# A change to a kernel

A Trainium2 kernel in raw Bass for eight cores. Each change is traced through the code before it is run; then its result is given, and at the end why.

## The inputs

From the reference program:

~~~python
D_MODEL = 1024
BATCH = 8
SEQ = 4096
DEPTH = 4
CHUNK = 64
N_MIXERS = 2
SSM_GROUP = 16
SSM_GROUPS = D_MODEL // SSM_GROUP
SSM_STATE = 64
DT_MIN = 1e-3
DT_MAX = 1e-1
POOL_WINDOWS = (2, 4, 8, 16)
POOL_GROUP = D_MODEL // len(POOL_WINDOWS)
D_FF = ((8 * D_MODEL // 3 + 127) // 128) * 128
N_EXPERTS = 8
TOP_K = 2
D_FF_EXPERT = 7 * D_MODEL // 2
N_EVEN = (DEPTH + 1) // 2
N_ODD = DEPTH // 2
EPS = 1e-6
kernel_name = 'hybrid_s5_pool_moe_adaln'
def setup_inputs(seed: int = 0) -> dict:
    key = jax.random.key(seed)
    ks = jax.random.split(key, 29)
    f32 = jnp.float32
    D = D_MODEL
    G, P, H = SSM_GROUPS, SSM_STATE, SSM_GROUP
    def nrm(k, shape, s):
        return jax.random.normal(k, shape, f32) * s
    n_idx = jnp.arange(P, dtype=f32)
    return {
        'x': nrm(ks[0], (BATCH, SEQ, D), 1.0),
        'c': nrm(ks[1], (BATCH, D), 1.0),
        'ada_w': nrm(ks[2], (DEPTH, D, 6 * D), 0.5 * D ** -0.5),
        'ada_b': nrm(ks[3], (DEPTH, 6 * D), 0.02),
        'norm_g': 1.0 + nrm(ks[4], (DEPTH, 2, D), 0.02),
        'ssm_in': nrm(ks[5], (N_EVEN, D, D), D ** -0.5),
        'ssm_log_dt': jax.random.uniform(ks[6], (N_EVEN, G), f32, math.log(DT_MIN), math.log(DT_MAX)),
        'ssm_lam_re': -0.5 + nrm(ks[7], (N_EVEN, G, P), 0.01),
        'ssm_lam_im': math.pi * n_idx + nrm(ks[8], (N_EVEN, G, P), 0.01),
        'ssm_b_re': nrm(ks[9], (N_EVEN, G, P, H), (2 * H) ** -0.5),
        'ssm_b_im': nrm(ks[10], (N_EVEN, G, P, H), (2 * H) ** -0.5),
        'ssm_c_re': nrm(ks[11], (N_EVEN, G, H, P), (2 * P) ** -0.5),
        'ssm_c_im': nrm(ks[12], (N_EVEN, G, H, P), (2 * P) ** -0.5),
        'ssm_d': nrm(ks[13], (N_EVEN, G, H), 1.0),
        'ssm_glu': nrm(ks[14], (N_EVEN, D, D), D ** -0.5),
        'ssm_out': nrm(ks[15], (N_EVEN, D, D), D ** -0.5),
        'pool_in': nrm(ks[16], (N_ODD, D, D), D ** -0.5),
        'pool_mix': nrm(ks[17], (N_ODD, len(POOL_WINDOWS), POOL_GROUP, POOL_GROUP), POOL_GROUP ** -0.5),
        'pool_scale': 1.0 + nrm(ks[18], (N_ODD, D), 0.1),
        'pool_out': nrm(ks[19], (N_ODD, D, D), D ** -0.5),
        'ffn_w1': nrm(ks[20], (N_EVEN, D, D_FF), D ** -0.5),
        'ffn_w3': nrm(ks[21], (N_EVEN, D, D_FF), D ** -0.5),
        'ffn_w2': nrm(ks[22], (N_EVEN, D_FF, D), D_FF ** -0.5),
        'router_w': nrm(ks[23], (N_ODD, D, N_EXPERTS), D ** -0.5),
        'router_b': nrm(ks[24], (N_ODD, N_EXPERTS), 0.01),
        'moe_w1': nrm(ks[25], (N_ODD, N_EXPERTS, D, D_FF_EXPERT), D ** -0.5),
        'moe_w3': nrm(ks[26], (N_ODD, N_EXPERTS, D, D_FF_EXPERT), D ** -0.5),
        'moe_w2': nrm(ks[27], (N_ODD, N_EXPERTS, D_FF_EXPERT, D), D_FF_EXPERT ** -0.5),
        'final_g': 1.0 + nrm(ks[28], (D,), 0.02),
    }
~~~

## The kernel

This version passes the check below. Parts that the changes do not touch are left out, as marked.

~~~python
# ... lines 1 to 3 stand in the diff
import concourse.bass as bass
import concourse.mybir as mybir
# ... lines 6 to 11 stand in the diff
SEQ = 4096
NB = 8
KC = 8
DEPTH = 4
DFF = 2816
# ... lines 17 to 22 stand in the diff
ENGS = ("pe", "dve", "act", "pool", "sp")
SAME_ENGINE_SYNC = True
DMA_RING = 8
SEM_CHUNK = 24000
class _Op:
    __slots__ = ("eng", "fn", "deps", "dma", "idx", "qidx", "waits")
class Prog:
# ... lines 30 to 36 left out
    def op(self, eng, fn, reads=(), writes=(), dma=False):
        o = _Op()
        o.eng = eng
        o.fn = fn
        o.dma = dma
        deps = set()
        for k in reads:
            w = self.last_w.get(k)
            if w is not None:
                deps.add(w)
        for k in writes:
            w = self.last_w.get(k)
            if w is not None:
                deps.add(w)
            for r in self.readers.get(k, ()):
                deps.add(r)
        oid = len(self.ops)
        o.deps = deps
        o.idx = self.eng_count[eng]
        self.eng_count[eng] += 1
        if dma:
            o.qidx = self.dma_count[eng]
            self.dma_count[eng] += 1
        else:
            o.qidx = -1
        self.ops.append(o)
        for k in writes:
            self.last_w[k] = oid
            self.readers[k] = []
        for k in reads:
            if k in writes:
                continue
            self.readers.setdefault(k, []).append(oid)
        return oid
    def barrier(self):
        lasts = {}
        dma_recent = {}
        for i, o in enumerate(self.ops):
            if o.dma:
                dma_recent.setdefault(o.eng, []).append(i)
            else:
                lasts[o.eng] = i
        deps = set(lasts.values())
        for e, lst in dma_recent.items():
            deps.update(lst[-DMA_RING:])
        for e in ENGS:
            o = _Op()
            o.eng = e
            o.fn = None
            o.dma = False
            o.deps = set(deps)
            o.idx = self.eng_count[e]
            self.eng_count[e] += 1
            o.qidx = -1
            self.ops.append(o)
        self.last_w = {}
        self.readers = {}
    def emit(self, stack):
# ... lines 95 to 153 left out
        for e in ENGS:
            k = (nsig[e] + SEM_CHUNK - 1) // SEM_CHUNK
            eng_sems[e] = [stack.enter_context(nc.semaphore(f"s_{e}_{c}")) for c in range(k)]
        ring = {}
        for e in ENGS:
            if self.dma_count[e] > 0:
                ring[e] = [stack.enter_context(nc.semaphore(f"r_{e}_{c}")) for c in range(DMA_RING)]
# ... lines 161 to 165 left out
        def sem_wait(h, kind, j):
# ... lines 167 to 172 left out
        def emit_engine(e, h):
            for i, o in enumerate(ops):
                if o.eng != e:
                    continue
                for kind, j in o.waits:
                    sem_wait(h, kind, j)
                    self.stats[e][1] += 1
                if o.dma and o.qidx >= DMA_RING:
                    sem_wait(h, "dma", dma_ids[e][o.qidx - DMA_RING])
# ... lines 182 to 186 left out
                ins = o.fn(h)
                self.stats[e][0] += 1
                if o.dma:
                    ins.then_inc(ring[e][o.qidx % DMA_RING], 16)
                elif i in sig:
                    sn = sig[i]
                    ins.then_inc(eng_sems[e][sn // SEM_CHUNK], 1)
            if self.dma_count[e] > 0:
                for pj in dma_ids[e][-DMA_RING:]:
                    sem_wait(h, "dma", pj)
        return emit_engine
class Arena:
    def __init__(self, ap):
        self.ap = ap
        self.n = ap.shape[1]
        self.o = 0
    def reset(self):
        self.o = 0
    def f32(self, *shape):
        n = int(np.prod(shape))
        assert self.o + n <= self.n, ("arena overflow", self.o, n, self.n)
        v = self.ap[:, self.o:self.o + n]
        self.o += n
        if len(shape) == 2:
            v = v.rearrange("p (a b) -> p a b", a=shape[0])
        elif len(shape) == 3:
            v = v.rearrange("p (a b c) -> p a b c", a=shape[0], b=shape[1])
        return v
    def bf16(self, *shape):
        n = int(np.prod(shape))
        assert n % 2 == 0
        assert self.o + n // 2 <= self.n, ("arena overflow", self.o, n, self.n)
        v = self.ap[:, self.o:self.o + n // 2].bitcast(BF16)
        self.o += n // 2
        if len(shape) == 2:
            v = v.rearrange("p (a b) -> p a b", a=shape[0])
        elif len(shape) == 3:
            v = v.rearrange("p (a b c) -> p a b c", a=shape[0], b=shape[1])
        return v
class Ctx:
    pass
def mm_acc(e, out, pairs):
    n = len(pairs)
    ins = None
    for i, (l, r) in enumerate(pairs):
        ins = e.matmul(out, lhsT=l, rhs=r, start=(i == 0), stop=(i == n - 1))
    return ins
def norm_mod(P, C, xt, xkey, h, hkey, gs, sh, bufs, tag, ncols, ps, pskey, h32=None, tmptag=None):
    sqb, tmp, rs = bufs
    if tmptag is None:
        tmptag = tag
    P.op("act", lambda e: e.activation(out=sqb, in_=xt, func=AF.Square), reads=[xkey], writes=[(tag, "sq")])
    P.op("pe", lambda e: mm_acc(e, ps[:, 0:ncols], [(C.ones_bf, sqb[:, k, :]) for k in range(KC)]),
         reads=[(tag, "sq")], writes=[pskey])
    P.op("act", lambda e: e.activation(out=rs, in_=ps[:, 0:ncols], func=AF.Sqrt, bias=C.eps_col, scale=1.0 / D),
         reads=[pskey], writes=[(tag, "rs")])
    P.op("dve", lambda e: e.reciprocal(out=rs, in_=rs), reads=[(tag, "rs")], writes=[(tag, "rs")])
    for k in range(KC):
        P.op("dve", lambda e, k=k: e.scalar_tensor_tensor(out=tmp[:, k, :], in0=xt[:, k, :], scalar=gs[:, k:k + 1],
                                                          in1=rs, op0=ALU.mult, op1=ALU.mult),
             reads=[xkey, (tag, "rs")], writes=[(tmptag, "tmp", k)])
        if h32 is not None:
            P.op("act", lambda e, k=k: e.activation(out=h32[:, k, :], in_=tmp[:, k, :], func=AF.Identity,
                                                    bias=sh[:, k:k + 1], scale=1.0),
                 reads=[(tmptag, "tmp", k)], writes=[(tmptag, "h32", k)])
            P.op("act", lambda e, k=k: e.copy(out=h[:, k, :], in_=h32[:, k, :]),
                 reads=[(tmptag, "h32", k)], writes=[(hkey, k)])
        else:
            P.op("act", lambda e, k=k: e.activation(out=h[:, k, :], in_=tmp[:, k, :], func=AF.Identity,
                                                    bias=sh[:, k:k + 1], scale=1.0),
                 reads=[(tmptag, "tmp", k)], writes=[(hkey, k)])
# ... lines 258 to 264 left out
def xview(ap):
    return ap.rearrange("(kc p) t -> p kc t", p=128)
def adaln_group(P, C, layer, gq, awb, key, psm):
    src = C.d_adaw[layer].rearrange("(kc p) n -> p kc n", p=128)[:, :, gq * 512:(gq + 1) * 512]
    P.op("pool", lambda e: e.dma_start(out=awb, in_=src), writes=[key], dma=True)
    def f(e):
        ins = None
        for jj in range(4):
            col = gq * 4 + jj
            for k in range(KC):
                ins = e.matmul(psm[:, col:col + 1], lhsT=awb[:, k, jj * 128:(jj + 1) * 128],
                               rhs=C.cndb[:, k:k + 1], start=(k == 0), stop=(k == KC - 1))
        return ins
# ... lines 278 to 287 left out
def phase_prologue(P, C, A):
# ... lines 289 to 303 left out
    P.barrier()
# ... lines 305 to 313 left out
def phase_s5(P, C, A, li, src, dst, sid, did):
    nc = C.nc
    j = li // 2
    T = 512
    NT = SEQ // T
# ... lines 319 to 353 left out
    for tt in range(NT):
# ... lines 355 to 357 left out
    CH = 1024
    mark = A.o
# ... lines 360 to 365 left out
        sl = slice(cc * CH, (cc + 1) * CH)
# ... lines 367 to 416 left out
    P.barrier()
    A.o = mark
    xt = A.f32(KC, T)
    tmp = A.f32(KC, T)
    sqb = A.bf16(KC, T)
    rs = A.f32(T)
# ... lines 423 to 441 left out
    p1 = A.f32(T)
    p2 = A.f32(T)
    sg = A.f32(T)
    PS = C.PS
    gs = C.gs[:, li, 0, :]
    sh = C.mod[:, li * 48 + 0: li * 48 + 8]
    g1 = C.mod[:, li * 48 + 16: li * 48 + 24]
    sv = xview(src)
    dv = xview(dst)
# ... lines 451 to 523 left out
        pb = 1 + (m % 2)
# ... lines 525 to 530 left out
        pb = 1 + (m % 2)
# ... lines 532 to 566 left out
    P.barrier()
def phase_ffn(P, C, A, li, src, dst, sid, did):
    j = li // 2
    T = 256
    NT = SEQ // T
# ... lines 572 to 577 left out
    v2 = C.d_ffn_w2[j].rearrange("(fc p) n -> p fc n", p=128)
    for f0 in range(0, NFC, 4):
        f1 = min(NFC, f0 + 4)
        P.op("pool", lambda e, f0=f0, f1=f1: e.dma_start(out=w2[:, f0:f1, :], in_=v2[:, f0:f1, :]), writes=[("w2", f0)], dma=True)
    P.barrier()
    xt = [A.f32(KC, T) for _ in range(2)]
    sqb = [A.bf16(KC, T) for _ in range(2)]
    rs = [A.f32(T) for _ in range(2)]
    h = [A.bf16(KC, T) for _ in range(2)]
    tmp = A.f32(KC, T)
    a = A.bf16(NFC, T)
    sg = [A.f32(T) for _ in range(2)]
    awb = A.bf16(KC, 512)
    PS = C.PS
    gs = C.gs[:, li, 1, :]
    sh = C.mod[:, li * 48 + 24: li * 48 + 32]
    g2 = C.mod[:, li * 48 + 40: li * 48 + 48]
    sv = xview(src)
    dv = xview(dst)
# ... lines 597 to 599 left out
        xk = ("xt", bb)
# ... lines 601 to 607 left out
        for fc in range(NFC):
# ... lines 609 to 626 left out
    P.barrier()
def phase_pool(P, C, A, li, src, dst, sid, did):
    j = li // 2
    T = 512
    NT = SEQ // T
# ... lines 632 to 643 left out
    P.barrier()
    xt = [A.f32(KC, T) for _ in range(2)]
    sqb = [A.bf16(KC, T) for _ in range(2)]
    rs = [A.f32(T) for _ in range(2)]
    h = [A.bf16(KC, T) for _ in range(2)]
    dm = [A.bf16(KC, T) for _ in range(2)]
    tmp = A.f32(KC, T)
# ... lines 651 to 658 left out
    PS = C.PS
    gs = C.gs[:, li, 0, :]
    sh = C.mod[:, li * 48 + 0: li * 48 + 8]
    g1 = C.mod[:, li * 48 + 16: li * 48 + 24]
    sv = xview(src)
    dv = xview(dst)
    W = (2, 4, 8, 16)
    nxt = li + 1
    for t in range(NT):
        bb = t % 2
        xk = ("xt", bb)
# ... lines 670 to 677 left out
        for m in range(KC):
            pb = 1 + (m % 2)
# ... lines 680 to 691 left out
            while sh_ < wsz:
                nb = bufs[bi]
# ... lines 694 to 714 left out
        for wgi in range(4):
            for mo in range(2):
                m = 2 * wgi + mo
                pb = 3 + (m % 2)
                P.op("pe", lambda e, wgi=wgi, mo=mo, pb=pb, bb=bb: mm_acc(e, PS[pb], [(wmix[:, wgi, ki, mo * 128:(mo + 1) * 128], dm[bb][:, 2 * wgi + ki, :])
                                                                                    for ki in range(2)]),
                     reads=[("dm", bb, 2 * wgi), ("dm", bb, 2 * wgi + 1)], writes=[("ps", pb)])
                P.op("act", lambda e, m=m, pb=pb: e.activation(out=zb[:, m, :], in_=PS[pb], func=AF.Identity, scale=psc[:, m:m + 1]),
                     reads=[("ps", pb)], writes=[("zb", m)])
        for m in range(KC):
            pb = 5 + (m % 2)
            P.op("pe", lambda e, m=m, pb=pb: mm_acc(e, PS[pb], [(w_out[:, k, m * 128:(m + 1) * 128], zb[:, k, :]) for k in range(KC)]),
                 reads=[("zb", k) for k in range(KC)], writes=[("ps", pb)])
            P.op("dve", lambda e, m=m, pb=pb, bb=bb: e.scalar_tensor_tensor(out=xt[bb][:, m, :], in0=PS[pb], scalar=g1[:, m:m + 1], in1=xt[bb][:, m, :],
                                                                          op0=ALU.mult, op1=ALU.add),
# ... lines 730 to 903 stand in the diff
    A.reset()
    xt = [A.f32(KC, T) for _ in range(2)]
    sqb = A.bf16(KC, T)
    rs = A.f32(T)
    PS = C.PS
    sv = xview(src)
    dv = xview(dst)
    for t in range(NT):
        xb = xt[t % 2]
        xk = ("xt", t % 2)
        P.op("sp", lambda e, t=t, xb=xb: e.dma_start(out=xb, in_=sv[:, :, t * T:(t + 1) * T]), reads=[(sid, t)], writes=[xk], dma=True)
        if do_norm:
            P.op("act", lambda e, xb=xb: e.activation(out=sqb, in_=xb, func=AF.Square), reads=[xk], writes=["sq"])
# ... lines 917 to 924 left out
    P.barrier()
def build_program(n_phases=8):
    nc = bass.Bass("TRN2", target_bir_lowering=False)
    C = Ctx()
    C.nc = nc
    def din(name, shape):
        return nc.dram_tensor(name, list(shape), F32, kind="ExternalInput").ap()
    d_x = din("xT", (D, SEQ))
    C.d_cond = din("condT", (128, KC))
    C.d_adaw = din("ada_w", (DEPTH, D, 6 * D))
    C.d_adab = din("adab", (128, DEPTH * 48))
    C.d_ng = din("ng", (128, DEPTH, 2, KC))
    C.d_fing = din("fing", (128, KC))
    C.d_ssm_in = din("ssm_in", (2, D, D))
    C.d_ssm_glu = din("ssm_glu", (2, D, D))
    C.d_ssm_out = din("ssm_out", (2, D, D))
    C.d_ssm_pq = din("ssm_pq", (2, 128, 3, 32))
    C.d_ssm_d = din("ssm_dT", (2, 128, KC))
    C.d_ssm_row = din("ssm_row", (2, 3, 128, 4096))
    C.d_ssm_bt = din("ssm_bt", (2, 2, 128, 4096))
    C.d_ssm_ct = din("ssm_ct", (2, 2, 128, 4096))
    C.d_pool_in = din("pool_in", (2, D, D))
    C.d_pool_mix = din("pool_mix", (2, 4, 256, 256))
    C.d_pool_scale = din("pool_scaleT", (2, 128, KC))
    C.d_pool_out = din("pool_out", (2, D, D))
    C.d_ffn_w1 = din("ffn_w1", (2, D, DFF))
    C.d_ffn_w3 = din("ffn_w3", (2, D, DFF))
    C.d_ffn_w2 = din("ffn_w2", (2, DFF, D))
    C.d_router_w = din("router_wT", (2, 128, KC, NE))
    C.d_router_b = din("router_bb", (2, 128, NE))
    C.d_moe_w1 = din("moe_w1", (2, NE, D, DFE))
    C.d_moe_w3 = din("moe_w3", (2, NE, D, DFE))
    C.d_moe_w2 = din("moe_w2", (2, NE, DFE, D))
# ... lines 958 to 963 stand in the diff
    with ExitStack() as st:
        P = Prog(nc)
        sb = lambda name, shape, dt=F32: st.enter_context(nc.sbuf_tensor(name, list(shape), dt))
        C.ones_bf = sb("ones_bf", (128, 128), BF16)[:]
        C.eps_col = sb("eps_col", (128, 1))[:]
        C.halfpi_col = sb("halfpi", (128, 1))[:]
# ... lines 970 to 975 stand in the diff
        C.ng = sb("ng_sb", (128, DEPTH, 2, KC))[:]
        C.gs = sb("gs_sb", (128, DEPTH, 2, KC))[:]
        C.fing = sb("fing_sb", (128, KC))[:]
        C.cndb = sb("cndb", (128, KC), BF16)[:]
        arena = sb("arena", (128, 50 * 1024 + 512))[:]
        A = Arena(arena)
# ... lines 982 to 987 stand in the diff
        phase_prologue(P, C, A)
        seqs = []
        for li in range(DEPTH):
            seqs.append(("mix", li))
            seqs.append(("ffn", li))
        seqs = seqs[:n_phases]
        cur, cur_id = d_x, "xin"
        nxt = [(xa, "xa"), (xb, "xb")]
        for pi, (kind, li) in enumerate(seqs):
            dstap, dst_id = nxt[pi % 2]
            if kind == "mix":
# ... lines 999 to 1012 left out
        with nc.Block() as block:
            @block.tensor
            def _(e):
                emit("pe", e)
            @block.vector
            def _(e):
                emit("dve", e)
            @block.scalar
            def _(e):
                emit("act", e)
            @block.gpsimd
            def _(e):
                emit("pool", e)
            @block.sync
            def _(e):
                emit("sp", e)
        C.stats = P.stats
# ... lines 1030 to 1032 left out
def prepare_inputs(inp, cores):
    f = lambda a: np.ascontiguousarray(np.asarray(a, np.float32))
    shared = {}
# ... lines 1036 to 1046 left out
        shared[k] = f(inp[k])
# ... lines 1048 to 1076 left out
    shared["ssm_row"] = row
    shared["ssm_bt"] = bt
    shared["ssm_ct"] = ct
    shared["ssm_dT"] = dT
    shared["pool_scaleT"] = np.stack([_colT(inp["pool_scale"][j]) for j in range(2)])
    shared["router_wT"] = np.ascontiguousarray(
        np.stack([f(inp["router_w"][j]).reshape(KC, 128, NE).transpose(1, 0, 2) for j in range(2)]))
    shared["router_bb"] = np.ascontiguousarray(
        np.stack([np.broadcast_to(f(inp["router_b"][j])[None, :], (128, NE)) for j in range(2)]))
    inv0 = np.zeros((128, 4, 512), np.float32)
    tpos = np.arange(1, 513, dtype=np.float32)
    for wg, w in enumerate((2, 4, 8, 16)):
# ... lines 1089 to 1094 stand in the diff
    c = np.asarray(inp["c"], np.float32)
    for b in cores:
        m = dict(shared)
        m["xT"] = np.ascontiguousarray(x[b].T)
        m["condT"] = _colT(c[b])
        maps.append(m)
    return maps
# ... lines 1102 to 1110 left out
~~~

## The check

Each version is built for the chip and then run in the instruction-level simulator with its race detector on. The run must end, and the outputs must be finite and agree with the reference within bounds. A version can fail by a data race, a semaphore race, a deadlock, NaN or inf, wrong values, a read of memory that it has not written, or a refusal by the build. The simulator fills memory that was never written with NaN and refuses most reads of bytes that still belong to an earlier tile. The race detector takes semaphore waits and drains, with what follows from them, as order. Queue order serves between TensorE's matmuls and transposes, except in the row-tile case below; on another engine it does not order a compute instruction's write after an earlier compute instruction's read, whatever the distance. It also counts as data races, when nothing orders them, two engines on one PSUM bank and 32-partition quadrant, reads included; two matmuls from different row tiles of one tiling mode into one bank and quadrant; and two Pool instructions in which different Q7 cores both read or both write the same 16 partitions, the cores being counted from each operand's start partition. A wait on an engine's compute instruction covers its earlier compute instructions. Most reads of SBUF or PSUM bytes last written under another tensor's name are refused, padding included.

## Change 1, to the kernel above

~~~diff
--- before.py
+++ after.py
@@ -1,3 +1,4 @@
+import itertools
 import math
 import numpy as np
 from contextlib import ExitStack
@@ -6,6 +7,7 @@
 from concourse.bass_utils import run_bass_kernel_spmd
 F32 = mybir.dt.float32
 BF16 = mybir.dt.bfloat16
+I32 = mybir.dt.int32
 ALU = mybir.AluOpType
 AF = mybir.ActivationFunctionType
 D = 1024
@@ -17,6 +19,7 @@
 NFC = DFF // 128
 NE = 8
 DFE = 3584
+NBLK = (SEQ * 2 + NE * 511) // 512
 EPS = 1e-6
 MAG = 12582912.0
 TWO_PI = 2.0 * math.pi
@@ -730,174 +733,275 @@
                  reads=[("ps", pb), xk], writes=[xk])
         P.op("sp", lambda e, t=t, bb=bb: e.dma_start(out=dv[:, :, t * T:(t + 1) * T], in_=xt[bb]), reads=[xk], writes=[(did, t)], dma=True)
     P.barrier()
+def routing_tables(P, C, A, j, L, NB_BLK, BS):
+    ge = A.f32(NE, 32)
+    R = A.f32(NE, 32)
+    cmp_ = A.f32(NE, 32)
+    selb = A.bf16(NE, 32)
+    f1 = A.f32(NE, 32)
+    f2 = A.f32(NE, 32)
+    tot = A.f32(NE, 32)
+    cs = A.f32(NE, 32)
+    seg = A.f32(NE, 32)
+    utri = A.bf16(128)
+    red = A.f32(32)
+    v1 = A.f32(32)
+    dd = A.f32(32)
+    nb = A.f32(NE)
+    nbt = A.f32(NE)
+    en = A.f32(NE)
+    off = A.f32(NE)
+    one8 = A.f32(NE)
+    ib = A.f32(NB_BLK)
+    eb = A.f32(NB_BLK)
+    ebt = A.f32(NB_BLK)
+    offc = A.f32(NB_BLK, 9)
+    cc9 = A.f32(NB_BLK, 9)
+    fl = lambda a: a.rearrange("p a b -> p (a b)")
+    P.op("sp", lambda e: e.dma_start(out=fl(seg), in_=C.d_seg), writes=["seg"], dma=True)
+    P.op("pool", lambda e: e.dma_start(out=utri, in_=C.d_utri), writes=["utri"], dma=True)
+    P.op("sp", lambda e: e.dma_start(out=ib, in_=C.d_iotab[:, 0:NB_BLK]), writes=["ib"], dma=True)
+    P.op("sp", lambda e: e.dma_start(out=fl(cc9), in_=C.d_cc9), writes=["cc9"], dma=True)
+    P.op("dve", lambda e: e.memset(one8, 1.0), writes=["one8"])
+    P.op("dve", lambda e: e.memset(R, 0.0), writes=["R"])
+    P.op("dve", lambda e: e.memset(eb, 0.0), writes=["eb"])
+    Lk = [("L", i) for i in range(32)]
+    for k in range(NE):
+        if k > 0:
+            P.op("dve", lambda e, k=k: e.tensor_tensor(out=ge[:, 0:k, :], in0=L[:, k:k + 1, :].to_broadcast([128, k, 32]),
+                                                       in1=L[:, 0:k, :], op=ALU.is_gt), reads=Lk, writes=["ge0"])
+            P.op("dve", lambda e, k=k: e.tensor_tensor(out=R[:, 0:k, :], in0=R[:, 0:k, :], in1=ge[:, 0:k, :], op=ALU.add),
+                 reads=["ge0", "R"], writes=["R"])
+        if k < NE - 1:
+            P.op("dve", lambda e, k=k: e.tensor_tensor(out=cmp_[:, k + 1:NE, :], in0=L[:, k:k + 1, :].to_broadcast([128, NE - 1 - k, 32]),
+                                                       in1=L[:, k + 1:NE, :], op=ALU.is_ge), reads=Lk, writes=["ge1"])
+            P.op("dve", lambda e, k=k: e.tensor_tensor(out=R[:, k + 1:NE, :], in0=R[:, k + 1:NE, :], in1=cmp_[:, k + 1:NE, :], op=ALU.add),
+                 reads=["ge1", "R"], writes=["R"])
+    P.op("dve", lambda e: e.tensor_scalar(out=fl(f1), in0=fl(R), scalar1=0.5, scalar2=None, op0=ALU.is_lt), reads=["R"], writes=["f1"])
+    P.op("dve", lambda e: e.tensor_scalar(out=fl(ge), in0=fl(R), scalar1=1.5, scalar2=None, op0=ALU.is_lt),
+         reads=["R"], writes=["ge0", "sel"])
+    P.op("dve", lambda e: e.tensor_tensor(out=fl(f2), in0=fl(ge), in1=fl(f1), op=ALU.subtract), reads=["sel", "f1"], writes=["f2"])
+    P.op("dve", lambda e: e.tensor_copy(out=fl(selb), in_=fl(ge)), reads=["sel"], writes=["selb"])
+    pm = lambda a: a.rearrange("p e i -> p i e")
+    AX = mybir.AxisListType.X
+    P.op("dve", lambda e: e.tensor_tensor(out=fl(R), in0=fl(L), in1=fl(f1), op=ALU.mult), reads=["f1"] + Lk, writes=["R"])
+    P.op("dve", lambda e: e.reduce_sum(out=v1, in_=pm(R), axis=AX), reads=["R"], writes=["v1"])
+    P.op("dve", lambda e: e.tensor_tensor(out=fl(cmp_), in0=fl(L), in1=fl(f2), op=ALU.mult), reads=["f2"] + Lk, writes=["ge1"])
+    P.op("dve", lambda e: e.reduce_sum(out=red, in_=pm(cmp_), axis=AX), reads=["ge1"], writes=["red"])
+    P.op("dve", lambda e: e.tensor_tensor(out=dd, in0=v1, in1=red, op=ALU.subtract), reads=["v1", "red"], writes=["dd"])
+    P.op("act", lambda e: e.activation(out=C.g1w, in_=dd, func=AF.Sigmoid), reads=["dd"], writes=["g1w"])
+    P.op("act", lambda e: e.activation(out=C.g2w, in_=dd, func=AF.Sigmoid, scale=-1.0), reads=["dd"], writes=["g2w"])
+    P.op("pe", lambda e: e.matmul(C.PS[2][:, 0:256], lhsT=utri, rhs=fl(selb), start=True, stop=True), reads=["utri", "selb"], writes=[("ps", 2)])
+    P.op("pe", lambda e: e.matmul(C.PS[3][:, 0:256], lhsT=C.ones_bf, rhs=fl(selb), start=True, stop=True), reads=["selb"], writes=[("ps", 3)])
+    P.op("dve", lambda e: e.tensor_copy(out=fl(tot), in_=C.PS[3][:, 0:256]), reads=[("ps", 3)], writes=["tot"])
+    P.op("dve", lambda e: e.tensor_tensor_scan(out=fl(cs), data0=fl(seg), data1=fl(tot), initial=0.0, op0=ALU.mult, op1=ALU.add),
+         reads=["seg", "tot"], writes=["cs"])
+    P.op("dve", lambda e: e.tensor_scalar(out=nb, in0=cs[:, :, 31], scalar1=1.0 / BS, scalar2=(BS - 1.0) / BS - 0.5 + 0.5 / BS,
+                                          op0=ALU.mult, op1=ALU.add), reads=["cs"], writes=["nb"])
+    P.op("dve", lambda e: e.tensor_scalar(out=nbt, in0=nb, scalar1=MAG, scalar2=None, op0=ALU.add), reads=["nb"], writes=["nbt"])
+    P.op("dve", lambda e: e.tensor_scalar(out=nb, in0=nbt, scalar1=MAG, scalar2=None, op0=ALU.subtract), reads=["nbt"], writes=["nb"])
+    P.op("dve", lambda e: e.tensor_tensor_scan(out=en, data0=one8, data1=nb, initial=0.0, op0=ALU.mult, op1=ALU.add),
+         reads=["one8", "nb"], writes=["en"])
+    P.op("dve", lambda e: e.tensor_tensor(out=off, in0=en, in1=nb, op=ALU.subtract), reads=["en", "nb"], writes=["off"])
+    P.op("dve", lambda e: e.tensor_scalar(out=off, in0=off, scalar1=float(BS), scalar2=None, op0=ALU.mult), reads=["off"], writes=["off"])
+    P.op("dve", lambda e: e.tensor_tensor(out=fl(cs), in0=fl(cs), in1=fl(tot), op=ALU.subtract), reads=["cs", "tot"], writes=["cs"])
+    P.op("dve", lambda e: e.tensor_tensor(out=fl(cs), in0=fl(cs), in1=C.PS[2][:, 0:256], op=ALU.add), reads=["cs", ("ps", 2)], writes=["cs"])
+    P.op("dve", lambda e: e.tensor_tensor(out=cs, in0=cs, in1=off.unsqueeze(2).to_broadcast([128, NE, 32]), op=ALU.add),
+         reads=["cs", "off"], writes=["cs"])
+    for fsel, fk, dst, dk in ((f1, "f1", C.sl1, "sl1"), (f2, "f2", C.sl2, "sl2")):
+        P.op("dve", lambda e, fsel=fsel: e.tensor_tensor(out=fl(R), in0=fl(cs), in1=fl(fsel), op=ALU.mult), reads=["cs", fk], writes=["R"])
+        P.op("dve", lambda e: e.reduce_sum(out=red, in_=pm(R), axis=AX), reads=["R"], writes=["red"])
+        P.op("dve", lambda e, dst=dst: e.tensor_copy(out=dst, in_=red), reads=["red"], writes=[dk])
+    for k in range(NE - 1):
+        P.op("dve", lambda e, k=k: e.tensor_scalar(out=ebt, in0=ib, scalar1=en[:, k:k + 1], scalar2=None, op0=ALU.is_gt),
+             reads=["ib", "en"], writes=["ebt"])
+        P.op("dve", lambda e: e.tensor_tensor(out=eb, in0=eb, in1=ebt, op=ALU.add), reads=["eb", "ebt"], writes=["eb"])
+    P.op("dve", lambda e: e.tensor_scalar(out=eb, in0=eb, scalar1=float(D * DFE), scalar2=None, op0=ALU.mult), reads=["eb"], writes=["eb"])
+    P.op("dve", lambda e: e.tensor_tensor(out=offc, in0=cc9, in1=eb.unsqueeze(2).to_broadcast([128, NB_BLK, 9]), op=ALU.add),
+         reads=["cc9", "eb"], writes=["offc"])
+    P.op("dve", lambda e: e.tensor_copy(out=C.offi, in_=fl(offc)), reads=["offc"], writes=["offi"])
+def dyn_load(C, e, dst, view, idx, top):
+    r = e.alloc_register(f"wofs{C.uid()}")
+    e.reg_load(r, C.offi[0:1, idx:idx + 1])
+    v = e.snap(r, donate=True, min_val=0, max_val=top)
+    ins = e.dma_start(out=dst, in_=bass.AP(view.tensor, v + view.offset if view.offset else v, view.ap))
+    e.free_register(r)
+    for x in ins.ins.ins:
+        if isinstance(x, mybir.RegisterAccessPattern):
+            e.free_register(bass.RegisterHandle(x.regref, e.engine))
+    return ins
 def phase_moe(P, C, A, li, src, dst, sid, did, final_out=None):
     j = li // 2
     T = 512
-    HT = 4
-    HN = HT * T
+    NT = SEQ // T
     PS = C.PS
     gs = C.gs[:, li, 1, :]
     sh = C.mod[:, li * 48 + 24: li * 48 + 32]
     g2 = C.mod[:, li * 48 + 40: li * 48 + 48]
     sv = xview(src)
     dv = xview(dst)
+    Xs, Ys = C.Xs, C.Ys
+    A.reset()
+    C.g1w = A.f32(32)
+    C.g2w = A.f32(32)
+    C.sl1 = A.f32(32).bitcast(I32)
+    C.sl2 = A.f32(32).bitcast(I32)
+    C.offi = A.f32(NBLK * 9).bitcast(I32)
+    mark0 = A.o
+    L = A.f32(NE, 32)
+    rw = A.f32(KC, NE)
+    rbb = A.f32(NE)
+    hT = A.bf16(32, D)
+    mark1 = A.o
+    xt = A.f32(KC, T)
+    tmp = A.f32(KC, T)
+    h32 = A.f32(KC, T)
+    hv = A.bf16(KC, T)
+    sqb = A.bf16(KC, T)
+    rs = A.f32(T)
+    P.op("sp", lambda e: e.dma_start(out=rw, in_=C.d_router_w[j]), writes=["rw"], dma=True)
+    P.op("sp", lambda e: e.dma_start(out=rbb, in_=C.d_router_b[j]), writes=["rbb"], dma=True)
+    for t in range(NT):
+        P.op("sp", lambda e, t=t: e.dma_start(out=xt, in_=sv[:, :, t * T:(t + 1) * T]), reads=[(sid, t)], writes=["xt"], dma=True)
+        norm_mod(P, C, xt, "xt", hv, "hv", gs, sh, (sqb, tmp, rs), "nm", T, PS[0], "ps0", h32=h32)
+        for sub in range(4):
+            i = t * 4 + sub
+            P.op("pe", lambda e, sub=sub: mm_acc(e, PS[1][:, 0:NE], [(h32[:, k, sub * 128:(sub + 1) * 128], rw[:, k, :]) for k in range(KC)]),
+                 reads=[("nm", "h32", k) for k in range(KC)] + ["rw"], writes=[("ps", 1)])
+            P.op("dve", lambda e, i=i: e.tensor_tensor(out=L[:, :, i], in0=PS[1][:, 0:NE], in1=rbb, op=ALU.add), reads=[("ps", 1), "rbb"], writes=[("L", i)])
+            pb = 4 + sub
+            pst = PS[pb].bitcast(BF16)
+            def tr(e, sub=sub, pst=pst):
+                ins = None
+                for k in range(KC):
+                    ins = e.transpose(pst[:, k * 128:(k + 1) * 128], hv[:, k, sub * 128:(sub + 1) * 128], C.ident_bf)
+                return ins
+            P.op("pe", tr, reads=[("hv", k) for k in range(KC)], writes=[("ps", pb)])
+            P.op("dve", lambda e, i=i, pst=pst: e.tensor_copy(out=hT[:, i, :], in_=pst), reads=[("ps", pb)], writes=[("hT", i)])
+    A.o = mark1
+    C.d_cc9 = C.d_cc9s[j]
+    routing_tables(P, C, A, j, L, NBLK, T)
+    for i in range(32):
+        for c, sl in ((0, C.sl1), (1, C.sl2)):
+            P.op("pool", lambda e, i=i, sl=sl: e.indirect_dma_start(
+                out=Xs, out_offset=bass.IndirectOffsetOnAxis(ap=sl[:, i:i + 1], axis=0), in_=hT[:, i, :], in_offset=None),
+                reads=[("hT", i), "sl%d" % (c + 1)], writes=[("Xs", c, i)], dma=True)
+    P.barrier()
+    A.o = mark0
+    NW = 3
     FG = 512
     NFG = DFE // FG
-    for half in range(2):
-        A.reset()
-        hH = A.bf16(KC, HN)
-        GW = A.f32(16, NE)
-        rw = A.f32(KC, NE)
-        rbb = A.f32(NE)
-        yacc = A.f32(KC, HN)
-        mark = A.o
-        xt = yacc[:, 0:2, :].rearrange("p a (b c) -> p (a b) c", b=4)
-        tmp = yacc[:, 2:4, :].rearrange("p a (b c) -> p (a b) c", b=4)
-        h32 = yacc[:, 4:6, :].rearrange("p a (b c) -> p (a b) c", b=4)
-        sqb = A.bf16(KC, T)
-        rs = A.f32(T)
-        L = A.f32(NE)
-        L2 = A.f32(NE)
-        eq1 = A.f32(NE)
-        eq2 = A.f32(NE)
-        sm = A.f32(8)
-        P.op("sp", lambda e: e.dma_start(out=rw, in_=C.d_router_w[j]), writes=["rw"], dma=True)
-        P.op("sp", lambda e: e.dma_start(out=rbb, in_=C.d_router_b[j]), writes=["rbb"], dma=True)
-        for tt in range(HT):
-            t = half * HT + tt
-            hv = hH[:, :, tt * T:(tt + 1) * T]
-            P.op("sp", lambda e, t=t: e.dma_start(out=xt, in_=sv[:, :, t * T:(t + 1) * T]), reads=[(sid, t)], writes=["xt"], dma=True)
-            norm_mod(P, C, xt, "xt", hv, ("hH", tt), gs, sh, (sqb, tmp, rs), "nm", T, PS[0], "ps0", h32=h32)
-            for sub in range(4):
-                si = tt * 4 + sub
-                P.op("pe", lambda e, sub=sub: mm_acc(e, PS[1][:, 0:NE], [(h32[:, k, sub * 128:(sub + 1) * 128], rw[:, k, :]) for k in range(KC)]),
-                     reads=[("nm", "h32", k) for k in range(KC)] + ["rw"], writes=[("ps", 1)])
-                P.op("dve", lambda e: e.tensor_tensor(out=L, in0=PS[1][:, 0:NE], in1=rbb, op=ALU.add), reads=[("ps", 1), "rbb"], writes=["L"])
-                P.op("dve", lambda e: e.reduce_max(out=sm[:, 0:1], in_=L, axis=mybir.AxisListType.X), reads=["L"], writes=["m1"])
-                P.op("dve", lambda e: e.tensor_scalar(out=eq1, in0=L, scalar1=sm[:, 0:1], scalar2=None, op0=ALU.is_equal),
-                     reads=["L", "m1"], writes=["eq1"])
-                P.op("dve", lambda e: e.scalar_tensor_tensor(out=L2, in0=eq1, scalar=-1e30, in1=L, op0=ALU.mult, op1=ALU.add),
-                     reads=["eq1", "L"], writes=["L2"])
-                P.op("dve", lambda e: e.reduce_max(out=sm[:, 1:2], in_=L2, axis=mybir.AxisListType.X), reads=["L2"], writes=["m2"])
-                P.op("dve", lambda e: e.tensor_scalar(out=eq2, in0=L2, scalar1=sm[:, 1:2], scalar2=None, op0=ALU.is_equal),
-                     reads=["L2", "m2"], writes=["eq2"])
-                P.op("dve", lambda e: e.tensor_tensor(out=sm[:, 2:3], in0=sm[:, 0:1], in1=sm[:, 1:2], op=ALU.subtract),
-                     reads=["m1", "m2"], writes=["dd"])
-                P.op("act", lambda e: e.activation(out=sm[:, 3:4], in_=sm[:, 2:3], func=AF.Sigmoid), reads=["dd"], writes=["p1"])
-                P.op("act", lambda e: e.activation(out=sm[:, 4:5], in_=sm[:, 2:3], func=AF.Sigmoid, scale=-1.0), reads=["dd"], writes=["p2"])
-                P.op("dve", lambda e: e.tensor_scalar(out=eq1, in0=eq1, scalar1=sm[:, 3:4], scalar2=None, op0=ALU.mult),
-                     reads=["eq1", "p1", "L2"], writes=["eq1"])
-                P.op("dve", lambda e, si=si: e.scalar_tensor_tensor(out=GW[:, si, :], in0=eq2, scalar=sm[:, 4:5], in1=eq1, op0=ALU.mult, op1=ALU.add),
-                     reads=["eq2", "p2", "eq1"], writes=[("GW", si)])
-        P.barrier()
-        A.o = mark
-        NWB = 2
-        w1g = [A.bf16(KC, FG) for _ in range(NWB)]
-        w3g = [A.bf16(KC, FG) for _ in range(NWB)]
-        w2g = [A.bf16(4, D) for _ in range(NWB)]
-        WB = [A.bf16(HN) for _ in range(2)]
-        a = [A.bf16(4, T) for _ in range(2)]
-        sg = [A.f32(T) for _ in range(2)]
-        sgw = [A.f32(T) for _ in range(2)]
-        def pre_expert(ex):
-            wb = WB[ex % 2]
-            wbk = ("WB", ex % 2)
-            for c4 in range(4):
-                def f(e, c4=c4):
-                    ins = None
-                    for s4 in range(4):
-                        si = c4 * 4 + s4
-                        ins = e.matmul(PS[0][:, s4 * 128:(s4 + 1) * 128], lhsT=GW[:, si, ex:ex + 1].to_broadcast([128, 128]),
-                                       rhs=C.ident32, start=True, stop=True)
-                    return ins
-                P.op("pe", f, reads=[("GW", c4 * 4 + s4) for s4 in range(4)], writes=[("ps", 0)])
-                P.op("act", lambda e, c4=c4: e.copy(out=wb[:, c4 * T:(c4 + 1) * T], in_=PS[0]), reads=[("ps", 0)], writes=[wbk])
-        def pre_fg(ex, fg, b):
-            f0 = fg * FG
-            v1 = C.d_moe_w1[j][ex].rearrange("(kc p) n -> p kc n", p=128)[:, :, f0:f0 + FG]
-            v3 = C.d_moe_w3[j][ex].rearrange("(kc p) n -> p kc n", p=128)[:, :, f0:f0 + FG]
-            v2 = C.d_moe_w2[j][ex][f0:f0 + FG, :].rearrange("(fc p) n -> p fc n", p=128)
-            P.op("pool", lambda e: e.dma_start(out=w1g[b], in_=v1), writes=[("w1g", b)], dma=True)
-            P.op("pool", lambda e: e.dma_start(out=w3g[b], in_=v3), writes=[("w3g", b)], dma=True)
-            P.op("pool", lambda e: e.dma_start(out=w2g[b], in_=v2), writes=[("w2g", b)], dma=True)
-        def stage1_fc(ex, tt, b, ab, fc):
-            wb = WB[ex % 2]
-            wbk = ("WB", ex % 2)
-            pg = 2 * (fc % 2)
-            pu = pg + 1
-            sb = fc % 2
-            P.op("pe", lambda e: mm_acc(e, PS[pg], [(w1g[b][:, k, fc * 128:(fc + 1) * 128], hH[:, k, tt * T:(tt + 1) * T]) for k in range(KC)]),
-                 reads=[("w1g", b)], writes=[("ps", pg)])
-            P.op("pe", lambda e: mm_acc(e, PS[pu], [(w3g[b][:, k, fc * 128:(fc + 1) * 128], hH[:, k, tt * T:(tt + 1) * T]) for k in range(KC)]),
-                 reads=[("w3g", b)], writes=[("ps", pu)])
-            P.op("act", lambda e: e.activation(out=sg[sb], in_=PS[pg], func=AF.Silu), reads=[("ps", pg)], writes=[("sg", sb)])
-            P.op("dve", lambda e: e.tensor_tensor(out=sgw[sb], in0=sg[sb], in1=wb[:, tt * T:(tt + 1) * T], op=ALU.mult),
-                 reads=[("sg", sb), wbk], writes=[("sgw", sb)])
-            P.op("dve", lambda e: e.tensor_tensor(out=a[ab][:, fc, :], in0=PS[pu], in1=sgw[sb], op=ALU.mult),
-                 reads=[("ps", pu), ("sgw", sb)], writes=[("a", ab, fc)])
-        def stage2(tt, b, ab, first):
-            for m in range(KC):
-                pb = 4 + (m % 4)
-                P.op("pe", lambda e, m=m, pb=pb: mm_acc(e, PS[pb], [(w2g[b][:, fc, m * 128:(m + 1) * 128], a[ab][:, fc, :]) for fc in range(4)]),
-                     reads=[("a", ab, fc) for fc in range(4)] + [("w2g", b)], writes=[("ps", pb)])
-                yv = yacc[:, m, tt * T:(tt + 1) * T]
-                if first:
-                    P.op("dve", lambda e, yv=yv, pb=pb: e.tensor_copy(out=yv, in_=PS[pb]), reads=[("ps", pb)], writes=[("yacc", m, tt)])
+    NFT = DFE // 128
+    XT = [A.bf16(KC, T) for _ in range(2)]
+    w1g = [A.bf16(KC, FG) for _ in range(NW)]
+    w3g = [A.bf16(KC, FG) for _ in range(NW)]
+    w2h = [A.bf16(NFT, 512) for _ in range(2)]
+    a = A.bf16(NFT, T)
+    sg = [A.f32(T) for _ in range(2)]
+    yst = [A.f32(512) for _ in range(4)]
+    v1 = C.d_moe_w1[0][0].rearrange("(kc p) n -> p kc n", p=128)[:, :, 0:FG]
+    v3 = C.d_moe_w3[0][0].rearrange("(kc p) n -> p kc n", p=128)[:, :, 0:FG]
+    v2 = C.d_moe_w2[0][0].rearrange("(fc p) n -> p fc n", p=128)[:, :, 0:512]
+    top = 2 * NE * D * DFE
+    def load_x(b):
+        P.op("sp", lambda e: e.dma_start_transpose(out=XT[b % 2], in_=Xs[b * T:(b + 1) * T, :]), writes=[("XT", b % 2)], dma=True)
+    def load_w13(b, fg, wb):
+        ix = b * 9 + fg
+        P.op("pool", lambda e: dyn_load(C, e, w1g[wb], v1, ix, (2 * NE - 1) * D * DFE + (NFG - 1) * FG), writes=[("w1g", wb)], dma=True)
+        P.op("pool", lambda e: dyn_load(C, e, w3g[wb], v3, ix, (2 * NE - 1) * D * DFE + (NFG - 1) * FG), writes=[("w3g", wb)], dma=True)
+    def load_w2(b, dh):
+        ix = b * 9 + 7 + dh
+        P.op("pool", lambda e: dyn_load(C, e, w2h[dh], v2, ix, (2 * NE - 1) * D * DFE + 512), writes=[("w2h", dh)], dma=True)
+    wc = 0
+    load_x(0)
+    for b in range(NBLK):
+        xT = XT[b % 2]
+        xk = ("XT", b % 2)
+        if b + 1 < NBLK:
+            load_x(b + 1)
+        for fg in range(NFG):
+            wb = wc % NW
+            wc += 1
+            load_w13(b, fg, wb)
+            if fg == NFG - 1:
+                load_w2(b, 0)
+                load_w2(b, 1)
+            for f4 in range(4):
+                fc = fg * 4 + f4
+                pg = 2 * (fc % 2)
+                pu = pg + 1
+                sb = fc % 2
+                P.op("pe", lambda e, wb=wb, f4=f4, pg=pg, xT=xT: mm_acc(e, PS[pg], [(w1g[wb][:, k, f4 * 128:(f4 + 1) * 128], xT[:, k, :]) for k in range(KC)]),
+                     reads=[("w1g", wb), xk], writes=[("ps", pg)])
+                P.op("pe", lambda e, wb=wb, f4=f4, pu=pu, xT=xT: mm_acc(e, PS[pu], [(w3g[wb][:, k, f4 * 128:(f4 + 1) * 128], xT[:, k, :]) for k in range(KC)]),
+                     reads=[("w3g", wb), xk], writes=[("ps", pu)])
+                P.op("act", lambda e, pg=pg, sb=sb: e.activation(out=sg[sb], in_=PS[pg], func=AF.Silu), reads=[("ps", pg)], writes=[("sg", sb)])
+                P.op("dve", lambda e, fc=fc, pu=pu, sb=sb: e.tensor_tensor(out=a[:, fc, :], in0=PS[pu], in1=sg[sb], op=ALU.mult),
+                     reads=[("ps", pu), ("sg", sb)], writes=[("a", fc)])
+        for dh in range(2):
+            for s in range(4):
+                g = dh * 4 + s
+                pb = 4 + g % 4
+                yb = g % 4
+                P.op("pe", lambda e, dh=dh, s=s, pb=pb: mm_acc(e, PS[pb], [(a[:, fc, s * 128:(s + 1) * 128], w2h[dh][:, fc, :]) for fc in range(NFT)]),
+                     reads=[("a", fc) for fc in range(NFT)] + [("w2h", dh)], writes=[("ps", pb)])
+                if g % 2 == 0:
+                    P.op("act", lambda e, pb=pb, yb=yb: e.copy(out=yst[yb], in_=PS[pb]), reads=[("ps", pb)], writes=[("yst", yb)])
                 else:
-                    P.op("dve", lambda e, yv=yv, pb=pb: e.tensor_tensor(out=yv, in0=PS[pb], in1=yv, op=ALU.add),
-                         reads=[("ps", pb), ("yacc", m, tt)], writes=[("yacc", m, tt)])
-        wcount = 0
-        acount = 0
-        pending = None
-        for ex in range(NE):
-            for fg in range(NFG):
-                b = wcount % NWB
-                wcount += 1
-                first = (ex == 0 and fg == 0)
-                for tt in range(HT):
-                    ab = acount % 2
-                    acount += 1
-                    if tt == 0:
-                        if fg == 0:
-                            pre_expert(ex)
-                        pre_fg(ex, fg, b)
-                    stage1_fc(ex, tt, b, ab, 0)
-                    if pending is not None:
-                        stage2(*pending)
-                    for fc in range(1, 4):
-                        stage1_fc(ex, tt, b, ab, fc)
-                    pending = (tt, b, ab, first)
-        stage2(*pending)
-        P.barrier()
-        A.o = mark
-        xt3 = [A.f32(KC, T) for _ in range(2)]
+                    P.op("dve", lambda e, pb=pb, yb=yb: e.tensor_copy(out=yst[yb], in_=PS[pb]), reads=[("ps", pb)], writes=[("yst", yb)])
+                r0 = b * T + s * 128
+                P.op("sp", lambda e, r0=r0, dh=dh, yb=yb: e.dma_start(out=Ys[r0:r0 + 128, dh * 512:(dh + 1) * 512], in_=yst[yb]),
+                     reads=[("yst", yb)], writes=[("Ys", b, g)], dma=True)
+    P.barrier()
+    A.o = mark0
+    xt3 = [A.f32(KC, T) for _ in range(2)]
+    NYB = 4
+    y1 = [A.f32(D) for _ in range(NYB)]
+    y2 = [A.f32(D) for _ in range(NYB)]
+    if final_out is not None:
+        fsq = A.bf16(KC, T)
+        frs = A.f32(T)
+    dvo = xview(final_out) if final_out is not None else dv
+    for t in range(NT):
+        xb = xt3[t % 2]
+        xk = ("xt3", t % 2)
+        P.op("sp", lambda e, t=t, xb=xb: e.dma_start(out=xb, in_=sv[:, :, t * T:(t + 1) * T]), reads=[(sid, t)], writes=[xk], dma=True)
+        for sub in range(4):
+            i = t * 4 + sub
+            yb = i % NYB
+            P.op("pool", lambda e, i=i, yb=yb: e.indirect_dma_start(out=y1[yb], out_offset=None, in_=Ys,
+                                                                    in_offset=bass.IndirectOffsetOnAxis(ap=C.sl1[:, i:i + 1], axis=0)),
+                 writes=[("y1", yb)], dma=True)
+            P.op("pool", lambda e, i=i, yb=yb: e.indirect_dma_start(out=y2[yb], out_offset=None, in_=Ys,
+                                                                    in_offset=bass.IndirectOffsetOnAxis(ap=C.sl2[:, i:i + 1], axis=0)),
+                 writes=[("y2", yb)], dma=True)
+            P.op("dve", lambda e, i=i, yb=yb: e.tensor_scalar(out=y1[yb], in0=y1[yb], scalar1=C.g1w[:, i:i + 1], scalar2=None, op0=ALU.mult),
+                 reads=[("y1", yb)], writes=[("y1", yb)])
+            P.op("dve", lambda e, i=i, yb=yb: e.scalar_tensor_tensor(out=y1[yb], in0=y2[yb], scalar=C.g2w[:, i:i + 1], in1=y1[yb],
+                                                                     op0=ALU.mult, op1=ALU.add),
+                 reads=[("y1", yb), ("y2", yb)], writes=[("y1", yb)])
+        for k in range(KC):
+            def tr(e, k=k):
+                ins = None
+                for sub in range(4):
+                    ins = e.transpose(PS[k][:, sub * 128:(sub + 1) * 128], y1[(t_ * 4 + sub) % NYB][:, k * 128:(k + 1) * 128], C.ident32)
+                return ins
+            t_ = t
+            P.op("pe", tr, reads=[("y1", (t * 4 + sub) % NYB) for sub in range(4)], writes=[("ps", k)])
+            P.op("dve", lambda e, k=k, xb=xb: e.scalar_tensor_tensor(out=xb[:, k, :], in0=PS[k], scalar=g2[:, k:k + 1], in1=xb[:, k, :],
+                                                                     op0=ALU.mult, op1=ALU.add),
+                 reads=[("ps", k), xk], writes=[xk])
         if final_out is not None:
-            fsq = A.bf16(KC, T)
-            frs = A.f32(T)
-        for tt in range(HT):
-            t = half * HT + tt
-            xb = xt3[tt % 2]
-            xk = ("xt3", tt % 2)
-            P.op("sp", lambda e, t=t, xb=xb: e.dma_start(out=xb, in_=sv[:, :, t * T:(t + 1) * T]), reads=[(sid, t)], writes=[xk], dma=True)
-            for m in range(KC):
-                P.op("dve", lambda e, m=m, xb=xb, tt=tt: e.scalar_tensor_tensor(out=xb[:, m, :], in0=yacc[:, m, tt * T:(tt + 1) * T],
-                                                                              scalar=g2[:, m:m + 1], in1=xb[:, m, :], op0=ALU.mult, op1=ALU.add),
-                     reads=[xk, ("yacc", m, tt)], writes=[xk])
-            if final_out is not None:
-                sqk = ("fsq", tt % 2)
-                P.op("act", lambda e, xb=xb: e.activation(out=fsq, in_=xb, func=AF.Square), reads=[xk], writes=["fsq"])
-                P.op("pe", lambda e: mm_acc(e, PS[0], [(C.ones_bf, fsq[:, k, :]) for k in range(KC)]), reads=["fsq"], writes=[("ps", 0)])
-                P.op("act", lambda e: e.activation(out=frs, in_=PS[0], func=AF.Sqrt, bias=C.eps_col, scale=1.0 / D), reads=[("ps", 0)], writes=["frs"])
-                P.op("dve", lambda e: e.reciprocal(out=frs, in_=frs), reads=["frs"], writes=["frs"])
-                for k in range(KC):
-                    P.op("dve", lambda e, k=k, xb=xb: e.scalar_tensor_tensor(out=xb[:, k, :], in0=xb[:, k, :], scalar=C.fing[:, k:k + 1], in1=frs,
-                                                                           op0=ALU.mult, op1=ALU.mult),
-                         reads=[xk, "frs"], writes=[xk])
-                fv = xview(final_out)
-                P.op("sp", lambda e, t=t, xb=xb, fv=fv: e.dma_start(out=fv[:, :, t * T:(t + 1) * T], in_=xb), reads=[xk], writes=[("out", t)], dma=True)
-            else:
-                P.op("sp", lambda e, t=t, xb=xb: e.dma_start(out=dv[:, :, t * T:(t + 1) * T], in_=xb), reads=[xk], writes=[(did, t)], dma=True)
-        P.barrier()
+            P.op("act", lambda e, xb=xb: e.activation(out=fsq, in_=xb, func=AF.Square), reads=[xk], writes=["fsq"])
+            P.op("pe", lambda e: mm_acc(e, PS[0], [(C.ones_bf, fsq[:, k, :]) for k in range(KC)]), reads=["fsq"], writes=[("ps", 0)])
+            P.op("act", lambda e: e.activation(out=frs, in_=PS[0], func=AF.Sqrt, bias=C.eps_col, scale=1.0 / D), reads=[("ps", 0)], writes=["frs"])
+            P.op("dve", lambda e: e.reciprocal(out=frs, in_=frs), reads=["frs"], writes=["frs"])
+            for k in range(KC):
+                P.op("dve", lambda e, k=k, xb=xb: e.scalar_tensor_tensor(out=xb[:, k, :], in0=xb[:, k, :], scalar=C.fing[:, k:k + 1], in1=frs,
+                                                                         op0=ALU.mult, op1=ALU.mult),
+                     reads=[xk, "frs"], writes=[xk])
+        P.op("sp", lambda e, t=t, xb=xb: e.dma_start(out=dvo[:, :, t * T:(t + 1) * T], in_=xb), reads=[xk], writes=[(did, t)], dma=True)
+    P.barrier()
 def phase_final(P, C, A, src, dst, sid, did, do_norm=True):
     T = 512
     NT = SEQ // T
@@ -958,6 +1062,13 @@
     C.d_inv0 = din("inv0", (128, 4, 512))
     d_tloc = din("tloc", (128, 512))
     d_ident = din("ident", (128, 128))
+    C.d_seg = din("seg", (128, 256))
+    C.d_utri = din("utri", (128, 128))
+    C.d_iotab = din("iotab", (128, 64))
+    d_cc9 = din("cc9", (2, 128, NBLK * 9))
+    C.d_cc9s = d_cc9
+    C.Xs = nc.dram_tensor("Xs", [NBLK * 512, D], BF16, kind="Internal").ap()
+    C.Ys = nc.dram_tensor("Ys", [NBLK * 512, D], F32, kind="Internal").ap()
     d_out = nc.dram_tensor("outT", [D, SEQ], F32, kind="ExternalOutput").ap()
     xa = nc.dram_tensor("xa", [D, SEQ], F32, kind="Internal").ap()
     xb = nc.dram_tensor("xb", [D, SEQ], F32, kind="Internal").ap()
@@ -970,6 +1081,9 @@
         C.magp_col = sb("magp", (128, 1))[:]
         C.magn_col = sb("magn", (128, 1))[:]
         C.ident32 = sb("ident32", (128, 128))[:]
+        C.ident_bf = sb("ident_bf", (128, 128), BF16)[:]
+        uid = itertools.count()
+        C.uid = lambda: next(uid)
         C.tloc = sb("tloc_sb", (128, 512))[:]
         C.mod = sb("mod", (128, DEPTH * 48))[:]
         C.adab = sb("adab_sb", (128, DEPTH * 48))[:]
@@ -982,6 +1096,14 @@
         C.PS = [st.enter_context(nc.psum_tensor(f"ps{i}", [128, 512], F32))[:] for i in range(8)]
         P.op("sp", lambda e: e.dma_start(out=C.tloc, in_=d_tloc), writes=["tloc"], dma=True)
         P.op("sp", lambda e: e.dma_start(out=C.ident32, in_=d_ident), writes=["ident"], dma=True)
+        P.op("dve", lambda e: e.tensor_copy(out=C.ident_bf, in_=C.ident32), reads=["ident"], writes=["ident_bf"])
+        zt = A.bf16(D)
+        P.op("dve", lambda e: e.memset(zt, 0.0), writes=["zt"])
+        for z in range(4):
+            zn = NBLK
+            P.op("sp", lambda e, z=z: e.dma_start(out=C.Xs[z * zn * 128:(z + 1) * zn * 128, :].rearrange("(n p) d -> p n d", p=128),
+                                                  in_=zt.unsqueeze(1).to_broadcast([128, zn, D])), reads=["zt"], writes=[("Xz", z)], dma=True)
+        P.barrier()
         P.op("dve", lambda e: e.memset(C.halfpi_col, math.pi / 2.0), writes=["halfpi"])
         P.op("dve", lambda e: e.memset(C.magp_col, MAG), writes=["magp"])
         P.op("dve", lambda e: e.memset(C.magn_col, -MAG), writes=["magn"])
@@ -1089,6 +1211,16 @@
         inv0[:, wg, :] = (1.0 / np.minimum(tpos, float(w)))[None, :]
     shared["inv0"] = inv0
     shared["tloc"] = np.ascontiguousarray(np.broadcast_to(np.arange(512, dtype=np.float32)[None, :], (128, 512)))
+    seg = np.ones((128, NE, 32), np.float32)
+    seg[:, :, 0] = 0.0
+    shared["seg"] = seg.reshape(128, 256)
+    shared["utri"] = np.ascontiguousarray(np.triu(np.ones((128, 128), np.float32), 1))
+    shared["iotab"] = np.ascontiguousarray(np.broadcast_to(np.arange(64, dtype=np.float32)[None, :] + 0.5, (128, 64)))
+    cc9 = np.zeros((2, 128, NBLK, 9), np.float32)
+    for j in range(2):
+        for c in range(9):
+            cc9[j, :, :, c] = float(j * NE * D * DFE + (c * 512 if c < 7 else (c - 7) * 512))
+    shared["cc9"] = cc9.reshape(2, 128, NBLK * 9)
     shared["ident"] = np.eye(128, dtype=np.float32)
     maps = []
     x = np.asarray(inp["x"], np.float32)
~~~

### Trace

1. Diff, in order.
 - Imports: `itertools`, `I32`, and `NBLK = (SEQ*2 + NE*511)//512`.
 - `routing_tables` is new: about twenty arena tiles, DMAs of `seg`, `utri`, `ib` and `cc9`, PSUM banks 2 and 3, outputs `C.g1w`, `C.g2w`, `C.sl1`, `C.sl2`, `C.offi`.
 - `dyn_load` is new: a register offset read from `C.offi`.
 - `phase_moe` is rewritten: router pass with banks 0, 1, 4 to 7, scatter to `Xs`, 23 expert blocks, `Ys`, then gather and combine.
 - `build_program`: new inputs, DRAM `Xs` and `Ys`, `ident_bf`, zero fill of `Xs`, a barrier.
 - `prepare_inputs`: `seg`, `utri`, `iotab`, `cc9`.

2. Block count. 8192 + 4088 = 12280, and 12280 // 512 = 23. The sum of ceil(n_e/512) over eight experts is at most floor(12280/512) = 23, so slots stay below 11776, the row count of `Xs` and `Ys`. `iotab` has 64 columns and 23 are read. Closed.

3. Can the fp32 weight offsets be exact above 2^24? The largest is about 15 × 3670016 + 3072, near 55 million. Every term is a multiple of 512, and 55e6/512 is far below 2^24, so fp32 holds each value exactly. `eb` counts seven comparisons, so it is at most 7. Closed.

4. SBUF total in bytes. The arena is 51712 × 4 = 206848. Beside it stand `ones_bf` 256, `ident32` 512, `ident_bf` 256, `tloc` 2048, `mod` 768, `adab` 768, `ng` 256, `gs` 256, `fing` 32, `cndb` 16 and four single columns. With each small tensor rounded up to 32 bytes that is 5312. The sum is 212160, under about 212,800 by about 650 bytes. It fits.

5. Arena inside the phase. `C.g1w` to `C.sl2` take 128 words and `C.offi` 207, so `mark0` = 335. `L` 256, `rw` 64, `rbb` 8 and `hT` 16384 give `mark1` = 17047. From there `xt` takes 4096 words, then `tmp`, `h32`, `hv`, `sqb`, `rs`, ending at 33943. The expert part ends at 335 + 4096 + 12288 + 14336 + 7168 + 1024 + 2048 = 41295. No overflow.

6. What happens between the router loop and the tables? The lines are `A.o = mark1`, `C.d_cc9 = C.d_cc9s[j]`, `routing_tables(...)`. No `P.barrier()` stands there. The new tiles therefore begin at word 17047, where `xt` lies. Relative to it: `ge` 0, `R` 256, `cmp_` 512, `selb` 768, `f1` 896, `f2` 1152, `tot` 1408, `cs` 1664, `seg` 1920 to 2175, `utri` 2176 to 2239, and the small tiles up to `cc9`, which ends at 2859. All of it is inside the 4096 words of `xt`.

7. Does a key order those accesses? `op` forms dependencies only from names in `last_w` and `readers`. `xt` is under "xt"; the new tiles are under "seg", "utri", "ib", "cc9", "R", "eb". The seg load, `P.op("sp", lambda e: e.dma_start(out=fl(seg), ...), writes=["seg"], dma=True)`, has an empty dependency set in layer 1. The only other wait is the ring rule `o.qidx >= DMA_RING`, which waits for the DMA eight places earlier on that queue. The last `xt` load is t = 7, immediately before `seg` on sp, so the ring does not cover it. The sp queue issues `seg` right behind it.

8. Are two DMAs on one queue ordered? The Trainium skill's DMA page says that descriptors are pipelined, that a later one does not imply an earlier write has finished, and that only the completion semaphore gives order. So the `xt` write of tile 7 (words 1920 to 2175, in chunks 3 and 4) and the `seg` write hit the same bytes with nothing between. The ACT `Square` and the DVE `scalar_tensor_tensor` reads of `xt` are unordered with `seg` too.

9. The pool queue is looser. `utri` is its first DMA in the phase, with no dependency, so after the preceding barrier and the ring wait it may land while tile 0 is still loading. Eight later `xt` loads then write over words 2176 to 2239. DVE's `memset` of `R` follows its own reads of `xt` without a wait either, and queue order does not count for that. The left-out part of `emit` turns dependencies into waits; no dependency exists here to turn.

10. Late binding. Functions run in `emit_engine` at `o.fn(h)`, after all phases have been recorded. `in_=C.d_cc9` is read then, so both MoE layers load `d_cc9s[1]`. The first would take the second layer's expert weights: values would be wrong even without the overlap. The other `C.` names resolve to the same arena offsets in both calls, and `t_` is harmless because (t_*4 + sub) % 4 = sub.

11. Remaining places. Bank 0 has the keys "ps0" and `("ps", 0)`, with barriers between the uses. Transposes write bf16 into banks 4 to 7 and DVE reads them, which is legal. The scatter is followed by a barrier before `load_x`, and `Ys` by one before the gathers. All DMA transposes are on sp, one stream. `xt3` and `y1` are reused under their own keys.

12. Weighing. The build shows no certain refusal in the printed lines. The wrong `cc9` layer would appear in the final comparison. The overlap of `seg`, `utri`, `ib` and `cc9` with `xt` has no wait in the first MoE layer on any schedule, so the race detector should meet it first. The forecast is a data race on the arena bytes after `mark1`.

Verdict before the run: it fails with a data race (chance of passing: 3 in 100).

### Result

The version was refused by the build.

~~~text
AssertionError: DMA transpose output arena starts 28 bytes past a 32-byte boundary of its SBUF partition; it must start on one, or hardware writes part of the output 32 bytes too far, past its end.
  line 1148, in build_program: @block.sync
  line 1150, in _: emit("sp", e)
  line 190, in emit_engine: ins = o.fn(h)
  line 907, in <lambda>: P.op("sp", lambda e: e.dma_start_transpose(out=XT[b % 2], in_=Xs[b * T:(b + 1) * T, :]), writes=[("XT", b % 2)], dma=True)
~~~

## Trying a fix

The message names `XT[b % 2]`, output of `dma_start_transpose`, 28 bytes past a 32-byte boundary. `C.g1w`, `C.g2w`, `C.sl1` and `C.sl2` take 128 words and `C.offi` takes 23 × 9 = 207, so `mark0` = 335, or 1340 bytes: 41 × 32 + 28. `XT` is the first tile after `A.o = mark0`; `XT[1]` lies 8192 bytes on and shares the remainder. The odd `C.offi` set it off. Rounding `mark0` up to eight words aligns both and leaves the 207-word shape of `C.offi` alone. No other printed DMA transposes. The refusal came before any run, so two faults of the trace remain and are mended as well: the unordered overlap with `xt` (steps 6 to 9) needs a barrier, and the late `C.d_cc9` (step 10) needs the call's own `j`.

~~~diff
--- before.py
+++ after.py
@@ -762,5 +762,5 @@
     P.op("pool", lambda e: e.dma_start(out=utri, in_=C.d_utri), writes=["utri"], dma=True)
     P.op("sp", lambda e: e.dma_start(out=ib, in_=C.d_iotab[:, 0:NB_BLK]), writes=["ib"], dma=True)
-    P.op("sp", lambda e: e.dma_start(out=fl(cc9), in_=C.d_cc9), writes=["cc9"], dma=True)
+    P.op("sp", lambda e: e.dma_start(out=fl(cc9), in_=C.d_cc9s[j]), writes=["cc9"], dma=True)
     P.op("dve", lambda e: e.memset(one8, 1.0), writes=["one8"])
     P.op("dve", lambda e: e.memset(R, 0.0), writes=["R"])
@@ -848,5 +848,5 @@
     C.sl2 = A.f32(32).bitcast(I32)
     C.offi = A.f32(NBLK * 9).bitcast(I32)
-    mark0 = A.o
+    mark0 = A.o = (A.o + 7) // 8 * 8
     L = A.f32(NE, 32)
     rw = A.f32(KC, NE)
@@ -880,5 +880,5 @@
             P.op("dve", lambda e, i=i, pst=pst: e.tensor_copy(out=hT[:, i, :], in_=pst), reads=[("ps", pb)], writes=[("hT", i)])
     A.o = mark1
-    C.d_cc9 = C.d_cc9s[j]
+    P.barrier()
     routing_tables(P, C, A, j, L, NBLK, T)
     for i in range(32):
~~~

`mark0` becomes 336 words, 1344 = 42 × 32 bytes, so both `XT` tiles start on a boundary; the expert part ends at 41296 of 51712 words. The barrier puts every access to `xt` before the table loads, and each layer loads its own `cc9`. The added risk is small. What remains is the untested part behind the refusal: the transpose's three-dimensional output, the indirect DMAs into `Xs`, and the register offsets. A pass is likelier than not. Chance of passing: 69 in 100.

The patched version passed the check.

The run confirms that the three edits together pass; it was a simulator run, not one on a chip. It tested no edit alone, so the need for the barrier and for the `C.d_cc9s[j]` edit is not proven by it. The patch cures the refusal and keeps the whole change. That the barrier orders every access to `xt` before the table loads rests on left-out lines of `emit`, which turn its dependencies into waits. The barrier gives up overlap of the table loads with the router loop; dropping `A.o = mark1` instead would put the tables beyond `xt`, ending near word 36803 of 51712.

## Why change 1 failed

The deciding rule is in the message, and the Trainium skill's page on DMA bandwidth and descriptors lists it too: the SBUF side of a DMA transpose must be 32-byte aligned. `Arena` advances only by the size asked for and rounds nothing. Before the change that did no harm here: the removed `phase_moe` filled its buffers by plain DMAs and engine writes, with no DMA transpose.

On a chip. The build refuses this version, so no program exists and nothing reaches a chip.

The trace in hindsight. Step 11 stopped short: "All DMA transposes are on sp, one stream." That line is true, but it checks stream exclusivity only and never the alignment of the destination. Step 5 had already printed `mark0` = 335, and taking its byte address modulo 32 would have shown the refusal. Step 12's "The build shows no certain refusal in the printed lines" is therefore false, and its ranking was wrong as well: this assertion fires in `emit`, before any simulated access.

The overlap of steps 6 to 9 and the late-bound `C.d_cc9` of step 10 follow from the printed code, but no run met either: the failing version was never simulated, and the patched version mends both.

Step 9 has two slips. Its claim that DVE's `memset` of `R` follows DVE's reads of `xt` without a wait is false: DVE's last write of `L` waits on PE, which waits on the ACT `h32` writes, which wait on those DVE reads, so they are ordered before the `memset`. And `NT` is 8, so seven `xt` loads follow tile 0, not eight. The unordered DMAs into `seg`, `utri`, `ib` and `cc9` are unaffected. The space sums of steps 4 and 5 recount correctly.

To carry over. When a change adds a DMA transpose into a buffer cut from a bump arena, compute where the output starts in its SBUF partition, in bytes modulo 32, from the arena's own start and every earlier allocation, odd-length tables such as 23 × 9 words included.
